# A change to a kernel

A Trainium2 kernel in Tile. Each change is traced through the code before it is run; then its result is given, and at the end why.

## The inputs

From the reference program:

~~~python
D_MODEL = 1024
BATCH = 1
SEQ = 256
DEPTH = 2
MEM_LEN = 256
HEAD_DIM = 64
LRU_WIDTH = 256
LRU_BLOCKS = 4
LRU_BLOCK = LRU_WIDTH // LRU_BLOCKS
CONV_WIDTH = 4
LRU_C = 8.0
FOX_HEADS = 8
FOX_WIDTH = FOX_HEADS * HEAD_DIM
RET_HEADS = 4
RET_WIDTH = RET_HEADS * HEAD_DIM
MIX_WIDTH = LRU_WIDTH + FOX_WIDTH + RET_WIDTH
SPLIT_SIZES = (LRU_WIDTH, LRU_WIDTH, FOX_WIDTH, FOX_WIDTH, FOX_WIDTH, FOX_HEADS, RET_WIDTH, RET_WIDTH, RET_WIDTH, RET_WIDTH)
IN_WIDTH = sum(SPLIT_SIZES)
CROSS_HEADS = 4
CROSS_HEAD_DIM = D_MODEL // CROSS_HEADS
D_FF = ((8 * D_MODEL + 3 * 256 - 1) // (3 * 256)) * 256
Q_BLOCK = 128
RET_CHUNK = 128
ROPE_THETA = 10000.0
EPS = 1e-6
NSA_HEADS = 8
NSA_KV_HEADS = 2
CMP_LEN = 32
CMP_STRIDE = 16
CMP_HIDDEN = 256
SLC_LEN = 64
SLC_TOPN = 16
NSA_WINDOW = 512
FORCE_SCORE = 1e4
SB_HEADS = 4
SWA_HEADS = 4
SWA_KV_HEADS = 2
SWA_WINDOW = 128
NUM_BUCKETS = 32
MAX_DISTANCE = 128
N_BIAS_HEADS = NSA_HEADS + SWA_HEADS
D_FF_2 = 2816
NORM_EPS = 1e-6
def setup_inputs(seed=0):
    out = dict(first_inputs(seed))
    for name, value in second_inputs(seed + 1).items():
        if name != "x":
            out[name + "_2"] = value
    return out
def setup_inputs(seed=0):
    import zlib
    import numpy as np
    out = dict(_drawn_inputs(seed))
    spreads = {}
    factors = {'post_mix_g': 2.709,
     'b_rg': 8.0,
     'b_ig': 8.0,
     'pre_cross_g': 3.152,
     'post_cross_g': 2.76,
     'pre_ffn_g': 2.673,
     'post_ffn_g': 3.909,
     'ffn1_norm_2': 8.0,
     'mix_norm_2': 8.0,
     'nsa_q_norm_2': 8.0,
     'nsa_k_norm_2': 8.0,
     'nsa_cmp_k_w1_2': 2.901,
     'nsa_cmp_k_w2_2': 2.865,
     'swa_q_norm_2': 8.0,
     'swa_k_norm_2': 8.0,
     'swa_sinks_2': 42.338,
     'ffn2_norm_2': 8.0}
    for name, (base, spread) in spreads.items():
        noise = np.random.default_rng([zlib.crc32(name.encode()), seed]).standard_normal(out[name].shape)
        drawn = base * np.exp(spread * noise) if base else spread * noise
        out[name] = __import__('jax').numpy.asarray(drawn.astype(out[name].dtype))
    for name, factor in factors.items():
        out[name] = (out[name] * factor).astype(out[name].dtype)
    return out
~~~

## The kernel

This version passes the check below. Parts that the changes do not touch are left out, as marked.

~~~python
import math
from contextlib import ExitStack, contextmanager
import concourse.bass as bass
import concourse.tile as tile
from concourse import mybir
from concourse._compat import with_exitstack
F32 = mybir.dt.float32
F32R = mybir.dt.float32r
BF16 = mybir.dt.bfloat16
I32 = mybir.dt.int32
AF = mybir.ActivationFunctionType
ALU = mybir.AluOpType
AX = mybir.AxisListType
PSUM = bass.MemoryType.PSUM
DRAM = bass.MemoryType.DRAM
DEPTH, D, S, P = 2, 1024, 256, 128
FF = 2816
EPS = 1e-6
NEG = -1e30
NPIECE = 6
NRAW = 3
PIECE = 1024
CHUNK = 2048
RET_HEADS = 4
TWO_PI = 2.0 * math.pi
C128 = {}
_o = 0
for _n, _w in (("ident", 128), ("anti", 128), ("ntri", 256), ("lneg", 128), ("causal", 128), ("decay", 1024),
               ("strict", 128), ("cmask", 30), ("cvalid", 30), ("kbd", 30), ("vbd", 8), ("freq", 32)):
    C128[_n] = (_o, _o + _w)
    _o += _w
C128_W = _o
C32 = {"rev": (0, 383), "fwd": (383, 383 + 480)}
PRM = 68
GAIN = {"cross": 36, "ffn": 44, "ffn1": 52, "ffn2": 60}
class Split:
# ... lines 37 to 43 stand in the diff
        self.products = self.end = 0.0
# ... lines 45 to 50 stand in the diff
    @contextmanager
    def pool(self, tc, bufs, **kw):
        with tc.tile_pool(bufs=bufs, **kw) as p:
            yield PacedPool(self, p, bufs)
    def idle(self, name):
        return max([self.read.get(name, 0.0)] + [t for _, _, t in self.written.get(name, ())])
    @staticmethod
    def span(a):
        row = a.ap[0][0] if a.ap else 1
        lo = a.offset % row if row else a.offset
        return a.tensor.name, lo, lo + 1 + sum((n - 1) * step for step, n in a.ap[1:])
    def there(self, a):
        name, lo, hi = self.span(a)
        return max([t for b, e, t in self.written.get(name, ()) if b < hi and lo < e], default=0.0)
    def op(self, name, op, args, kwargs):
        aps = [a for a in list(args) + list(kwargs.values()) if hasattr(a, "tensor")]
        if op == "preload_act_table_set":
            self.table = "ln"
            self.at[name] = max(self.at[name], self.products) + 1.3
        if not aps:
            return
        out, ins = aps[0], aps[1:]
        size = lambda a: math.prod(a.shape[1:])
        start = max([self.there(a) for a in ins] + [self.products])
        start = max(start, self.free.get(out.tensor.name, 0.0))
        if "dma" in op:
            start = self.at[name] = max(start, self.at[name])
            took = math.prod(out.shape) * 4 / 360e3
            self.loads = max(self.loads, self.products) + took
# ... lines 80 to 100 stand in the diff
                self.written[t] = [w for w in self.written.get(t, ()) if not (lo <= w[0] and w[1] <= hi)][-24:] + [(lo, hi, done)]
        for a in ins:
            self.read[a.tensor.name] = max(done, self.read.get(a.tensor.name, 0.0))
        self.end = max(self.end, done)
class PacedPool:
    def __init__(self, pace, pool, bufs):
        self.pace, self.pool, self.bufs, self.rings = pace, pool, bufs, {}
    def tile(self, shape, dtype, tag, name, bufs=None):
        t = self.pool.tile(shape, dtype, tag=tag, name=name, bufs=bufs) if bufs else self.pool.tile(shape, dtype, tag=tag, name=name)
        ring = self.rings.setdefault(tag, [])
        self.pace.free[t.tensor.name] = self.pace.idle(ring[-(bufs or self.bufs)]) if len(ring) >= (bufs or self.bufs) else 0.0
        ring.append(t.tensor.name)
        return t
class Paced:
    def __init__(self, pace, name, engine):
        self.pace, self.name, self.engine = pace, name, engine
    def __getattr__(self, op):
        f = getattr(self.engine, op)
        def call(*args, **kwargs):
            self.pace.op(self.name, op, args, kwargs)
            return f(*args, **kwargs)
        return call
class Weights:
    def __init__(self, nc, ctx, tc):
        self.nc = nc
        self.raw_pool = ctx.enter_context(nc.pool(tc, name="w_raw", bufs=NRAW))
        self.pool = ctx.enter_context(nc.pool(tc, name="w_split", bufs=NPIECE))
        self.chunks, self.pieces = [], []
        self.loaded = self.made = self.taken = self.done_n = 0
        self.limit = None
    def plan(self, ap, c0, c1, k0, k1, a_chunk, a_piece, split=True, gain=None, halves=0, beside=None):
        b = c1 - c0
        if halves:
            v = ap.rearrange("(g r d) n -> g d r n", g=2, r=halves)
        for k in range(k0, k1, a_chunk):
            a = min(a_chunk, k1 - k)
            ci = len(self.chunks)
            if halves:
                parts = [(slice(64 * g, 64 * g + 64), v[g][:, k : k + a, c0:c1]) for g in (0, 1)]
            else:
                parts = [(slice(0, P), ap[k * P : (k + a) * P, c0:c1].rearrange("(a p) n -> p a n", p=P))]
            parts = [(ps, slice(0, b), v_) for ps, v_ in parts]
            if beside is not None:
                parts.append((slice(0, P), slice(b, 2 * b), beside[k * P : (k + a) * P, c0:c1].rearrange("(a p) n -> p a n", p=P)))
            self.chunks.append((parts, a, b * (1 if beside is None else 2)))
            for j in range(0, a, a_piece):
                n = min(a_piece, a - j)
                self.pieces.append([ci, j, n, b * (1 if beside is None else 2), split, j + n >= a, None, list(range(k + j, k + j + n)), gain])
    def start(self, n):
        self.raw = {}
        for _ in range(n):
            self._load()
    def _load(self):
        if self.loaded >= len(self.chunks):
            return
        parts, a, b = self.chunks[self.loaded]
        t = self.raw_pool.tile([P, CHUNK], F32, tag="raw", name=f"raw{self.loaded}")
        v = t[:, : a * b].rearrange("p (a n) -> p a n", a=a)
        for ps, cs, ap in parts:
            self.nc.sync.dma_start(v[ps, :, cs], ap)
        self.raw[self.loaded] = v
        self.loaded += 1
    def _make_upto(self, n):
        end = self.nc.end
        self._split(min(n, len(self.pieces)))
        self.nc.end = end
    def _split(self, n):
        nc = self.nc
        while self.made < n:
            p = self.pieces[self.made]
            ci, j, a, b, split, last = p[:6]
            if ci >= self.loaded:
                return
            raw = self.raw[ci][:, j : j + a, :]
            if split:
                hi = self.pool.tile([P, PIECE], F32R, tag="hi", name=f"whi{self.made}")
                lo = self.pool.tile([P, PIECE], F32R, tag="lo", name=f"wlo{self.made}")
                if p[8] is None:
                    flat = raw.rearrange("p a n -> p (a n)")
                    nc.scalar.copy(hi[:, : a * b], flat)
# ... lines 181 to 195 left out
    def take(self):
# ... lines 197 to 199 left out
        assert self.made > i, "a piece is asked for before its buffers are free"
        return self.pieces[i][6] + (self.pieces[i][7], i)
    def refill(self):
        n = self.done_n + NPIECE - 1
        self._make_upto(n if self.limit is None else min(n, self.limit))
    def ahead(self):
        self._make_upto(self.done_n + NPIECE)
    def allow(self, n, full=False):
        self.limit = None if n is None else self.made + n
# ... lines 209 to 212 left out
    def done(self, i):
# ... lines 214 to 222 left out
def tile_two_blocks(ctx, tc, I, out):
# ... lines 224 to 260 left out
    def mm(ps, a, b, start, stop, beside=False):
        nc.beside = beside
        nc.tensor.matmul(ps, a, b, start=start, stop=stop)
        nc.beside = False
# ... lines 265 to 268 left out
    def until(t):
        if t > nc.products:
            yield t
    def pump(force=False):
        def step(item):
            sides.remove(item)
            nc.end = nc.products
# ... lines 276 to 279 left out
            item[1] = nc.end if r is True else r or 0.0
            item[2] = r is False
            sides.append(item)
            return r is not False
        moved = any([step(i) for i in list(sides) if i[2]])
        for _ in range(len(sides) + 1):
            ready = [i for i in sides if not i[2]]
            due = [i for i in ready if i[1] <= nc.products + 0.3 and aux_free() <= nc.products + 0.3]
            if due:
                step(due[0])
            elif force and ready and not moved:
                i = min(ready, key=lambda i: i[1])
                nc.products = max(nc.products, i[1], aux_free())
# ... lines 293 to 297 left out
    def finish(gen):
        while any(i[0] is gen for i in sides):
            pump(force=True)
    def two_aux():
        while max([nc.idle(a) for a in auxs[-2:]], default=0.0) > nc.products + 0.3:
            yield max(nc.idle(a) for a in auxs[-2:])
    def pairs(n, scores, rows, turned, out):
        at = {}
        for i in range(n + 2):
            if 1 <= i <= n:
                yield from until(at.pop(("scores", i - 1)))
                if rows:
                    rows(i - 1)
                    at["rows"] = nc.end
                    yield
            if i >= 2:
                yield from until(at.pop(("turned", i - 2)))
                yield from out(i - 2)
            if 1 <= i <= n:
                if rows:
                    yield from until(at.pop("rows"))
                yield from two_aux()
                turned(i - 1)
                at["turned", i - 1] = nc.end
                yield
            if i < n:
                yield from two_aux()
                scores(i)
                at["scores", i] = nc.end
                yield
    HALF = (slice(0, 64), slice(64, P))
    def pair_scores(q, k):
        pss = aux(), aux()
        for c, qs, ks in ((slice(0, P), slice(0, P), slice(0, P)), (slice(P, 384), slice(P, S), slice(0, S))):
            for u in (0, 1):
                mm(pss[u][:, c], q[HALF[u], qs], k[HALF[u], ks], True, True, beside=u > 0)
        return pss
    def pair_scores_T(q, k):
        pss = aux(), aux()
        for c, ks, qs in ((slice(0, S), slice(0, P), slice(0, S)), (slice(S, 384), slice(P, S), slice(P, S))):
            for u in (0, 1):
                mm(pss[u][:, c], k[HALF[u], ks], q[HALF[u], qs], True, True, beside=u > 0)
# ... lines 340 to 354 left out
    def pair_pv(dst, ws, vs, start=True, stop=True):
        for kt, (c0, c1, q0) in enumerate(((0, S, 0), (S, 384, P))):
            for u in (0, 1):
                mm(dst[HALF[u], q0:S], vs[u][:, kt, :], ws[u][:, c0:c1], start and kt == 0, stop and kt == 1, beside=u > 0)
# ... lines 359 to 362 left out
    def need(T, kt, t):
        while (kt, t) not in T.ready:
            assert pump(force=True), f"nothing makes k tile {kt} of token tile {t}"
    def drain():
        while pump(force=True):
# ... lines 368 to 382 left out
    def nat_blocks(T, blocks, skew=0, after=None):
# ... lines 384 to 389 left out
        for i, n, mk, cb, st in seq:
            if st is not None:
                cur = {"dst": None, "mk": mk}
            items.append((i, n, cb, cur))
        def run(item, piece, t):
            i, n, cb, st = item
            if st["dst"] is None:
                st["dst"] = st["mk"]()
            mm_nat(st["dst"][0], T, t, piece, i == 0, i == n - 1)
            if t == 1 and i == n - 1 and cb:
                nc.end = nc.products
# ... lines 401 to 408 left out
        for k, piece in enumerate(held):
            run(items[k], piece, 1)
            W.done(piece[3])
            pump()
        for k in range(len(held), len(items)):
# ... lines 414 to 417 left out
            W.done(piece[3])
# ... lines 419 to 424 left out
    def stat_block(T, npieces, ncb, cb, dst=None):
        a = dst if dst is not None else acc()
        for i in range(npieces):
# ... lines 428 to 441 left out
            W.done(idx)
            pump()
        nc.end = nc.products
# ... lines 445 to 448 left out
    def out_rows(kt_of, npieces, tail, chain, n_fill=0, both=False, head=0, late=None):
# ... lines 450 to 452 left out
        def get(i):
            hi, lo, kts, idx = W.take()
            T, base = kt_of(kts[0])
            return T, (hi, lo, [k - base for k in kts], idx), i == 0, i == npieces - 1
        def go(t, T, piece, first, last):
            mm_nat(dst, T, t, piece, first, last)
            if t == 1:
                W.done(piece[3])
        if head:
            some = [get(i) for i in range(head)]
# ... lines 463 to 468 left out
        for i in range(head, npieces - tail):
            s = get(i)
# ... lines 471 to 473 left out
        for i in range(npieces - tail, npieces):
            held.append(get(i))
# ... lines 476 to 479 left out
        upto = lambda c, at: any(p == at for p in c)
        post, nxt = chain.post is not None, chain.next
        direct = nxt and nxt.g is None
# ... lines 483 to 509 left out
        else:
            for i, _ in enumerate(fill_steps(n_fill)):
# ... lines 512 to 514 left out
                elif i == 1:
# ... lines 516 to 546 left out
    def squares(src, junk):
        ss = sm(2, "ss")
        for c in (0, 1):
            v = src[:, c * 512 : (c + 1) * 512]
            nc.scalar.activation(junk(c), v.rearrange("p (a n) -> p a n", a=4), AF.Square, scale=1.0 / 32.0, accum_out=ss[:, c : c + 1])
        return ss
    def rstd(ss, r=None):
        v = sm(1, "v")
        r = sm(1, "r") if r is None else r
# ... lines 556 to 573 left out
    class Norm:
        def __init__(self, g_row, T=None):
            self.g = None if g_row is None else gain(g_row)
            self.T = split_T() if T is None else T
# ... lines 578 to 580 left out
        def steps(self, t, src):
            h = gpool.tile([P, D], F32, tag="h", name=nm("h"))
            if self.g is None:
# ... lines 584 to 602 left out
        def late(self, at):
            for c in (0, 1):
                self.T.late[at + c] = lambda c=c: to_T(self.T, self.h[1][:, c * 512 :], 1, 4 * c, 4)
    class Chain:
        def __init__(self, post_row, scale, make_next):
            self.post = None if post_row is None else gain(post_row)
            self.scale = scale
            self.next = make_next()
        def steps(self, t, y):
            xt = x[:, t, :]
            halves = [slice(c * 512, (c + 1) * 512) for c in (0, 1)]
            if self.post is not None:
# ... lines 615 to 621 left out
            else:
                for cs in halves:
                    nc.vector.scalar_tensor_tensor(xt[:, cs], y[:, cs], self.scale, xt[:, cs], op0=ALU.mult, op1=ALU.add)
                    if self.next is None:
                        nc.sync.dma_start(out[0, t * P : (t + 1) * P, cs], xt[:, cs])
            if self.next is not None:
                yield from self.next.steps(t, xt)
    FBLOCKS = [(c, min(c + 512, FF)) for c in range(0, FF, 512)]
    def plan_ffn(g, u, d, gain):
        for c0, c1 in FBLOCKS:
# ... lines 632 to 634 left out
            else:
                W.plan(g, c0, c1, 0, 8, 4, 2, gain=gain, beside=u)
        W.plan(d, 0, D, 0, FF // P, 2, 1)
    def ffn(norm, chain_maker, n_fill, edge=0):
        T = norm.T
        with nc.pool(tc, name=nm("ffn"), bufs=2) as fp:
# ... lines 641 to 684 left out
            out_rows(lambda k: (A, 0), FF // P, 4 if n_fill or chain.post is None else 5, chain, n_fill)
# ... lines 686 to 702 left out
    def log1p_series(mk, t, n):
        z, z2, p = mk(), mk(), mk()
        nc.vector.tensor_scalar(z, t, 2.0, None, op0=ALU.add)
        nc.vector.reciprocal(z, z)
        nc.vector.tensor_mul(z, z, t)
        nc.vector.tensor_mul(z2, z, z)
        nc.vector.tensor_scalar(p, z2, 1.0 / 17, 1.0 / 15, op0=ALU.mult, op1=ALU.add)
        nc.vector.tensor_mul(p, p, z2)
        for c in (13, 11, 9, 7, 5, 3, 1):
            if c > 1:
                nc.vector.scalar_tensor_tensor(p, p, 1.0 / c, z2, op0=ALU.add, op1=ALU.mult)
            else:
                nc.vector.scalar_tensor_tensor(p, p, 1.0, z, op0=ALU.add, op1=ALU.mult)
        nc.vector.tensor_scalar(p, p, 2.0, None, op0=ALU.mult)
        return p
    lru_consts = []
    def make_lru_consts():
        out = cpool.tile([P, DEPTH, 8], F32, tag="lruc", name="lruc")
        mk = lambda: mem["pool"].tile([P, DEPTH, 2], F32, tag="sp", name=nm("sp"), bufs=6)
        pv = prm.rearrange("p (l c) -> p l c", l=DEPTH)
        e, m = mk(), mk()
        nc.scalar.activation(e, pv[:, :, 14:16], AF.Abs)
        nc.scalar.activation(e, e, AF.Exp, scale=-1.0)
        nc.vector.tensor_scalar(m, pv[:, :, 14:16], -1.0, 0.0, op0=ALU.mult, op1=ALU.max)
        nc.vector.tensor_scalar(out[:, :, 4:8], pv[:, :, 10:14], 0.5, None, op0=ALU.mult)
        yield True
        p = log1p_series(mk, e, 2)
        nc.vector.tensor_add(m, m, p)
        yield True
        nc.vector.tensor_scalar(out[:, :, 0:2], m, 4.0, None, op0=ALU.mult)
        nc.vector.tensor_scalar(out[:, :, 2:4], m, -4.0, None, op0=ALU.mult)
        lru_consts.append(out)
    def mixer1(l, T, cos, sin, next_maker):
        with nc.pool(tc, name=nm("mix1"), bufs=2) as mp:
            one = lambda shape, tag, dt=F32: mp.tile(shape, dt, tag=tag, name=nm(tag), bufs=1)
            M = split_T()
            causal = const(mp, "causal")
            ntri = mp.tile([P, S], F32, tag="dec", name=nm("ntri"))
            nc.sync.dma_start(ntri, cst[:, C128["ntri"][0] : C128["ntri"][1]])
            bd = one([P, 4, P], "bd")
            nc.gpsimd.memset(bd, 0.0)
            for g_, wn in enumerate(("w_rg", "w_ig")):
                for half in (0, 1):
                    nc.sync.dma_start(bd[half * 64 : half * 64 + 64, 2 * g_ : 2 * g_ + 2, half * 64 : half * 64 + 64],
                                      I[wn][l, half::2].rearrange("b i j -> i b j"))
            bf = bcast_row(mp, I["fox_b_f"][l], 8, "bf")
            flags = set()
            fv = one([P, 2, 512], "fv")
            rvg = one([P, 2, 512], "rvg")
            fkT, fqT = one([P, 4, S], "fkT"), one([P, 4, S], "fqT")
            cdram = dpool.tile([8, S], F32, tag="cdram", name=nm("cdram"), bufs=2)
            def fv_done(a):
                nc.scalar.copy(fv.rearrange("p t n -> p (t n)"), a)
            def rvg_done(a):
                nc.vector.tensor_copy(rvg.rearrange("p t n -> p (t n)"), a)
                flags.add("rvg")
            def forget(a):
                n = 16
                mk = lambda: mp.tile([P, 16], F32, tag="fgt", name=nm("fgt"), bufs=6)
                f, e, m = mk(), mk(), mk()
                v = lambda t_: t_.rearrange("p (t h) -> p t h", t=2)
                fT = mp.tile([P, S], F32, tag="dec", name=nm("fT"))[:8]
                nc.vector.tensor_copy(fT, a[:8, :S])
                yield True
                ps = aux()
                for t in (0, 1):
                    turn(ps[:, t * 8 : t * 8 + 8], fT[:, t * P : (t + 1) * P], ident[:8, :8])
                nc.vector.tensor_tensor(v(f), ps[:, :16].rearrange("p (t n) -> p t n", t=2),
                                        bf.rearrange("p (o h) -> p o h", o=1).to_broadcast([P, 2, 8]), op=ALU.add)
                nc.scalar.activation(e, f, AF.Abs)
                nc.scalar.activation(e, e, AF.Exp, scale=-1.0)
                nc.vector.tensor_scalar(m, f, 0.0, None, op0=ALU.min)
                yield True
                p = log1p_series(mk, e, n)
                nc.vector.tensor_sub(m, m, p)
                yield True
                ps = aux()
                lf = v(m)
                mm(ps[:8, :S], lf[:, 0, :], ntri, start=True, stop=False)
                mm(ps[:8, P:S], lf[:, 1, :], ntri[:, :P], start=False, stop=True)
                c = mp.tile([P, S], F32, tag="dec", name=nm("negc"))[:8]
                nc.vector.tensor_copy(c, ps[:8, :S])
                nc.sync.dma_start(cdram, c)
            def fox():
                nbs, sums, ri, sc, pt, ob = {}, {}, {}, {}, {}, {}
                def load_nb(h):
                    nb = nbs[h] = mp.tile([P, 384], F32, tag="nb", name=nm("nb"), bufs=3)
                    nc.scalar.dma_start(nb[:, P:384], cdram[h, :].partition_broadcast(P))
                    nc.gpsimd.tensor_tensor(nb[:, :P], nb[:, P : 2 * P], causal, op=ALU.add)
                    nc.gpsimd.tensor_tensor(nb[:, 2 * P :], nb[:, 2 * P :], causal, op=ALU.add)
                def scores(b):
                    if b:
                        load_nb(2 * b + 1)
                    pss = pair_scores(fqT[:, b, :], fkT[:, b, :])
                    sums[b] = sm(4, "fsum")
                    sc[b] = []
                    for u in (0, 1):
                        nb = nbs.pop(2 * b + u)
                        s = mp.tile([P, 384], F32, tag="sc", name=nm("sc"))
                        for t, (c0, c1) in enumerate(((0, P), (P, 384))):
                            ngm = sm(1, "ngm")
                            nc.vector.tensor_tensor_reduce(s[:, c0:c1], pss[u][:, c0:c1], nb[:, c0:c1], -1.0, 1e38, ALU.add, ALU.min, ngm)
                            nc.scalar.activation(s[:, c0:c1], s[:, c0:c1], AF.Exp, bias=ngm, scale=-1.0, accum_out=sums[b][:, 2 * u + t : 2 * u + t + 1])
                        sc[b].append(s)
                    if b < 3:
                        load_nb(2 * b + 2)
                def rows(b):
                    ri = sm(4, "fri")
                    nc.vector.reciprocal(ri, sums.pop(b))
                    pair_scale(sc[b], ri)
                def turned(b):
                    pt[b] = pair_turn(sc.pop(b), lambda: mp.tile([P, 384], F32, tag="pt", name=nm("pt")))
                def out_(b):
                    if b % 2 == 0:
                        ob[0] = obank()
                        yield from until(nc.free[ob[0].tensor.name])
                    pair_pv(ob[0][:, (b % 2) * S : (b % 2 + 1) * S], pt.pop(b), [fv[:, :, h * 64 : h * 64 + 64] for h in (2 * b, 2 * b + 1)])
                    if b % 2 == 1:
                        put_T(M, 1 + b, ob[0])
                load_nb(0)
                load_nb(1)
                yield
                yield from pairs(4, scores, rows, turned, out_)
            lxf = one([P, 2 * (3 + S)], "lxp")
            lxp = lxf.rearrange("p (b q) -> p b q", b=2)
            lys = one([P, 2, S], "lys")
            def lxly_done(a):
                nc.gpsimd.memset(lxp[:, :, 0:3], 0.0)
                nc.scalar.copy(lxp[:, :, 3:], a[:, :512].rearrange("p (b q) -> p b q", b=2))
                nc.vector.tensor_copy(lys.rearrange("p b q -> p (b q)"), a[:, 512:])
                side(lru())
            def lru():
                big = lambda tag: mp.tile([P, 2, S], F32, tag=tag, name=nm(tag), bufs=1)
                cv, thr, thi_, av = big("cv"), big("thr"), big("thi_"), big("av")
                th = lxf[:, : 2 * S].rearrange("p (b q) -> p b q", b=2)
                while not lru_consts:
                    yield False
                sp4, sp4n, hb = (lru_consts[0][:, l, c : c + n] for c, n in ((0, 2), (2, 2), (4, 4)))
                for b in (0, 1):
                    nc.vector.tensor_scalar(cv[:, b, :], lxp[:, b, 0:S], pcol(l, 4 * b), pcol(l, 8 + b), op0=ALU.mult, op1=ALU.add)
                    for j in (1, 2, 3):
                        nc.vector.scalar_tensor_tensor(cv[:, b, :], lxp[:, b, j : j + S], pcol(l, 4 * b + j), cv[:, b, :], op0=ALU.mult, op1=ALU.add)
                    yield True
                for g_, dst in ((0, thr), (1, thi_)):
                    ps = aux()
                    for b in (0, 1):
                        mm(ps[:, b * S : (b + 1) * S], bd[:, 2 * g_ + b, :], cv[:, b, :], start=True, stop=True)
                    for b in (0, 1):
                        nc.scalar.activation(dst[:, b, :], ps[:, b * S : (b + 1) * S], AF.Tanh, scale=0.5, bias=hb[:, 2 * g_ + b : 2 * g_ + b + 1])
                    yield True
                for b in (0, 1):
                    nc.scalar.activation(av[:, b, :], thr[:, b, :], AF.Exp, scale=sp4n[:, b : b + 1], bias=sp4n[:, b : b + 1])
                    nc.scalar.activation(th[:, b, :], thr[:, b, :], AF.Tanh, scale=sp4[:, b : b + 1], bias=sp4[:, b : b + 1])
                fl = lambda t_: t_.rearrange("p b q -> p (b q)")
                nc.gpsimd.tensor_tensor(fl(thr), fl(lys), fl(lys), op=ALU.mult)
                yield True
                nc.vector.tensor_scalar(fl(thr), fl(thr), 0.044715, 1.0, op0=ALU.mult, op1=ALU.add)
                nc.gpsimd.tensor_tensor(fl(thr), fl(thr), fl(lys), op=ALU.mult)
                nc.vector.scalar_tensor_tensor(fl(thi_), fl(thi_), 1.0, fl(cv), op0=ALU.add, op1=ALU.mult)
                nc.gpsimd.tensor_tensor(fl(cv), fl(av), fl(av), op=ALU.mult)
                yield True
                nc.scalar.activation(fl(thr), fl(thr), AF.Tanh, scale=math.sqrt(2.0 / math.pi))
                nc.vector.scalar_tensor_tensor(fl(th), fl(cv), 1.0, fl(th), op0=ALU.add, op1=ALU.mult)
                yield True
                nc.scalar.activation(fl(th), fl(th), AF.Sqrt)
                nc.vector.scalar_tensor_tensor(fl(lys), fl(thr), 1.0, fl(lys), op0=ALU.add, op1=ALU.mult)
                yield True
                nc.vector.scalar_tensor_tensor(fl(th), fl(thi_), 0.5, fl(th), op0=ALU.mult, op1=ALU.mult)
                for b in (0, 1):
                    nc.vector.tensor_tensor_scan(cv[:, b, :], av[:, b, :], th[:, b, :], 0.0, op0=ALU.mult, op1=ALU.add)
                yield True
                nc.vector.scalar_tensor_tensor(fl(cv), fl(lys), 0.5, fl(cv), op0=ALU.mult, op1=ALU.mult)
                put(M.hi[:, 0:2, :], M.lo[:, 0:2, :], cv)
                for kt in (0, 1):
                    for t in (0, 1):
                        M.ready.add((kt, t))
                flags.add("lru")
            rot = one([P, 2, 512], "rot")
            rqkT = one([P, 4, S], "rqkT")
            def rqk_done(a):
                tmp = []
                for t in (0, 1):
                    v = a[:, t * 512 : (t + 1) * 512].rearrange("p (g f) -> p g f", f=32)
                    xs = mp.tile([P, 16, 32], F32, tag="xs", name=nm("xs"), bufs=1)
                    ro = rot[:, t, :].rearrange("p (g f) -> p g f", f=32)
                    nc.vector.tensor_tensor(ro, v, cos[:, t : t + 1, :].to_broadcast([P, 16, 32]), op=ALU.mult)
                    nc.vector.tensor_tensor(xs, v, sin[:, t : t + 1, :].to_broadcast([P, 16, 32]), op=ALU.mult)
                    r2 = ro.rearrange("p (h s) f -> p h s f", s=2)
                    x2 = xs.rearrange("p (h s) f -> p h s f", s=2)
                    nc.gpsimd.tensor_tensor(r2[:, :, 0, :], r2[:, :, 0, :], x2[:, :, 1, :], op=ALU.subtract)
                    nc.gpsimd.tensor_tensor(r2[:, :, 1, :], r2[:, :, 1, :], x2[:, :, 0, :], op=ALU.add)
                side(ret())
            def load_decay(h):
                t = mp.tile([P, S], F32, tag="dec", name=nm("dec"))
                o = C128["decay"][0] + h * S
                nc.scalar.dma_start(t, cst[:, o : o + S])
                return t
            def ret():
                yield True
                ry, sg = (rot[:, t, :].rearrange("p (t n) -> p t n", t=2) for t in (0, 1))
                for t in (0, 1):
                    ps = aux()
# ... lines 905 to 909 left out
                ws, at = {}, {}
                for b in range(2 + 1):
                    if b >= 1:
                        if b == 1:
                            while "rvg" not in flags:
# ... lines 915 to 917 left out
                        yield from until(at.pop(b - 1))
# ... lines 919 to 921 left out
                    if b < 2:
# ... lines 923 to 929 left out
                        at[b] = nc.end
# ... lines 931 to 960 left out
            W.done(idx)
# ... lines 962 to 992 left out
    def fill_steps(n):
# ... lines 994 to 996 left out
        for l, kind, c in todo:
            if kind == "k" or c % 2 == 0:
                a = acc()
            for i in (0, 1):
# ... lines 1001 to 1016 left out
                W.done(idx)
# ... lines 1018 to 1021 left out
                elif i == 1 and c % 2 == 1:
# ... lines 1023 to 1043 left out
    def cross(l, norm, next_maker):
        T = norm.T
        with nc.pool(tc, name=nm("cross"), bufs=2) as mp:
# ... lines 1047 to 1058 left out
            def head(h, qT):
# ... lines 1060 to 1070 left out
                for t in (0, 1):
                    nc.scalar.activation(pr[:, t, :], ps[:, t * S : (t + 1) * S], AF.Exp, bias=ngm[:, t : t + 1], scale=norm.r[t], accum_out=sums[:, t : t + 1])
# ... lines 1073 to 1139 left out
    def bias_rows(bp):
# ... lines 1141 to 1146 left out
        yield nc.products + 12.0
# ... lines 1148 to 1167 left out
    def bias_squares(bp):
# ... lines 1169 to 1175 left out
        for h in range(0, 12, 2):
            if h + 2 < 12:
                load(h + 2)
            yield nc.products + (12.0 if h == 0 else 2.5)
# ... lines 1180 to 1205 left out
    def mixer2(l, T, next_maker):
        with nc.pool(tc, name=nm("mix2"), bufs=2) as mp:
# ... lines 1208 to 1242 left out
            def probs(ring, ps, bias, sum_, ngm, first=1e38):
                sc = r3[ring]()
                for t, (c0, c1, b) in enumerate(((0, P, bias[:, P:]), (P, 384, bias))):
                    nc.vector.tensor_tensor_reduce(sc[:, c0:c1], ps[:, c0:c1], b, -1.0, first, ALU.add, ALU.min, ngm[:, t : t + 1])
                    nc.scalar.activation(sc[:, c0:c1], sc[:, c0:c1], AF.Exp, bias=ngm[:, t : t + 1], scale=-1.0, accum_out=sum_[:, t : t + 1])
                return sc
            hold = {}
            def svwq_done(a):
                v = halves(a)
                nc.scalar.copy(sv, v[:, :, :S])
                hold["sv at"] = nc.end
# ... lines 1254 to 1263 left out
            def swa():
                while "wqk_ready" not in hold or "blocks" not in hold:
# ... lines 1266 to 1304 left out
                def out_(r):
                    if r == 0:
                        while "cmp" not in hold:
# ... lines 1308 to 1323 left out
            def sb():
# ... lines 1325 to 1348 left out
                def out_(b):
                    if b == 0:
                        while "wqk" not in hold:
                            yield False
                        yield from until(hold["sv at"])
# ... lines 1354 to 1425 left out
            def compress_mm():
                while "blocks" not in hold or "sb" not in hold:
# ... lines 1428 to 1431 left out
                for k in (0, 1):
                    for i in range(4):
                        w, _, kts, idx = W.take()
                        for j, kt in enumerate(kts):
                            mm(a[32 * j : 32 * j + 32, k * S : k * S + S], blocks[:, k, kt, :], w[:, j, :], i == 0, i == 3, beside=j > 0)
                        W.done(idx)
# ... lines 1438 to 1441 left out
            def nsa():
# ... lines 1443 to 1481 left out
                def out_(i):
# ... lines 1483 to 1488 left out
                    if i % 4 == 3:
                        while "pcT" not in hold:
# ... lines 1491 to 1495 left out
            def compress_attention(a):
# ... lines 1497 to 1533 left out
                nc.scalar.activation(kc[:30, 0, :], ps[:30, :64], AF.Square, scale=0.125, accum_out=ss[:30])
# ... lines 1535 to 1576 left out
            def gate_done(a):
                while "sb" not in hold:
# ... lines 1579 to 1589 left out
            def up(kt0, n, g0, first):
# ... lines 1591 to 1593 left out
                for t in (0, 1):
                    for i, (hi, lo, kts, idx) in enumerate(held):
                        mm_nat(dst, Y, t, (hi, lo, [kt0 + k for k in kts], idx), i == 0, i == n - 1)
                        if t == 1:
                            W.done(idx)
# ... lines 1599 to 1631 left out
    for ph, l in phases:
        if ph == "mixer1":
            plan_mixer1(l)
        elif ph == "cross":
            plan_cross(l)
        elif ph == "mixer2":
            plan_mixer2(l)
        elif ph == "ffn":
# ... lines 1640 to 1677 left out
    for i, (ph, l) in enumerate(phases):
        if ph == "mixer1":
            cur = mixer1(l, cur.T, cos, sin, maker(i)).next
        elif ph == "cross":
            cur = cross(l, cur, maker(i))
        elif ph == "ffn":
# ... lines 1684 to 1697 left out
def _constants():
# ... lines 1699 to 1722 left out
    put("freq", np.broadcast_to(np.float32(10000.0) ** (-np.arange(32, dtype=np.float32) / np.float32(32)), (P, 32)))
# ... lines 1724 to 1752 left out
def kernel(**inputs):
# ... lines 1754 to 1763 left out
    for name, a in data.items():
        arrays[f"in_{name}_dram"] = a
        args[name] = nc.dram_tensor(f"in_{name}_dram", a.shape, _mybir.dt.from_np(a.dtype), kind="ExternalInput").ap()
# ... lines 1767 to 1771 left out
~~~

## The check

Each version is built for the chip and then run in the instruction-level simulator with its race detector on. The run must end, and the outputs must be finite and agree with the reference within bounds. A version can fail by a data race, a semaphore race, a deadlock, NaN or inf, wrong values, a read of memory that it has not written, or a refusal by the build. The simulator fills memory that was never written with NaN and refuses most reads of bytes that still belong to an earlier tile. Tile gives a tile its slot at its first write; tiles of one tag take their slots in the order in which the code first writes them, while other ready work may be reordered; a deadlock over slots is found when the kernel is built. The race detector takes semaphore waits and drains, with what follows from them, as order. Queue order serves between TensorE's matmuls and transposes, except in the row-tile case below; on another engine it does not order a compute instruction's write after an earlier compute instruction's read, whatever the distance. It also counts as data races, when nothing orders them, two engines on one PSUM bank and 32-partition quadrant, reads included; two matmuls from different row tiles of one tiling mode into one bank and quadrant; and two Pool instructions in which different Q7 cores both read or both write the same 16 partitions, the cores being counted from each operand's start partition. A wait on an engine's compute instruction covers its earlier compute instructions. Most reads of SBUF or PSUM bytes last written under another tensor's name are refused, padding included.

## Change 1, to the kernel above

~~~diff
--- before.py
+++ after.py
@@ -37,7 +37,7 @@
     def __init__(self, hi, lo):
         self.hi, self.lo, self.ready, self.late = hi, lo, set(), {}
 class Pace:
-    FIXED = {"vector": (0.065, 1.045e-3), "scalar": (0.075, 0.86e-3), "gpsimd": (0.13, 2.15e-3)}
+    FIXED = {"vector": (0.15, 1.06e-3), "scalar": (0.14, 0.89e-3), "gpsimd": (0.25, 3.3e-3)}
     TABLES = {AF.Exp: ("exp", "ln"), AF.Tanh: ("exp",), AF.Ln: ("ln",), AF.Sin: ("sin",), AF.Sqrt: ("sqrt",), AF.Silu: ("silu",)}
     def __init__(self, nc):
         self.nc, self.table = nc, None
@@ -45,6 +45,7 @@
         self.at, self.written, self.read, self.free = {}, {}, {}, {}
         self.loads = 0.0
         self.beside = False
+        self.main = True
         for name in ("tensor", "vector", "scalar", "gpsimd", "sync"):
             self.at[name] = 0.0
             setattr(self, name, Paced(self, name, getattr(nc, name)))
@@ -80,21 +81,32 @@
             done = max(self.loads, start + took) + 1.5
         elif name == "tensor":
             moving = aps[2] if op == "matmul" else aps[0]
-            rate = 1 if moving.dtype == F32R else 2 if op == "transpose" else 4
-            self.products = start + (0.007 if self.beside else max(0.027, size(moving) * rate / 2400.0) + 0.004)
-            done = self.products + 0.1
+            main = moving.dtype == F32R
+            if op == "transpose":
+                took = 0.109
+            elif self.beside:
+                took = 0.007
+            elif main:
+                took = (size(moving) + 32) / 2400.0
+            else:
+                took = max(0.224, size(moving) * 4 / 2400.0)
+            self.products = start + took + (0.09 if main != self.main else 0.0)
+            self.main = main
+            done = self.products + 0.25
         else:
             fixed, each = self.FIXED[name]
             n = max(size(a) for a in aps)
             if kwargs.get("op") == ALU.pow:
-                fixed, each = 0.3, 0.165
+                fixed, each = 0.9, 0.165
             if name == "scalar" and op == "activation":
                 f = next((a for a in list(args) + list(kwargs.values()) if isinstance(a, AF)), None)
                 if f in self.TABLES and self.table not in self.TABLES[f]:
                     self.table = self.TABLES[f][0]
                     self.at[name] = max(start, self.at[name]) + 1.3
-            self.at[name] = max(start, self.at[name]) + (fixed + each * n) + (0.09 if kwargs.get("accum_out") is not None else 0.0)
-            done = self.at[name] + 0.1
+            if name == "scalar" and op == "activation":
+                fixed, each = 0.3, 0.8e-3
+            self.at[name] = max(start, self.at[name]) + (fixed + each * n) + (0.19 if kwargs.get("accum_out") is not None else 0.0)
+            done = self.at[name] + 0.15
         for a in [out, kwargs.get("accum_out")]:
             if a is not None:
                 t, lo, hi = self.span(a)
@@ -783,6 +795,7 @@
                 c = mp.tile([P, S], F32, tag="dec", name=nm("negc"))[:8]
                 nc.vector.tensor_copy(c, ps[:8, :S])
                 nc.sync.dma_start(cdram, c)
+                flags.add("cdram")
             def fox():
                 nbs, sums, ri, sc, pt, ob = {}, {}, {}, {}, {}, {}
                 def load_nb(h):
@@ -819,6 +832,8 @@
                     pair_pv(ob[0][:, (b % 2) * S : (b % 2 + 1) * S], pt.pop(b), [fv[:, :, h * 64 : h * 64 + 64] for h in (2 * b, 2 * b + 1)])
                     if b % 2 == 1:
                         put_T(M, 1 + b, ob[0])
+                while "cdram" not in flags:
+                    yield False
                 load_nb(0)
                 load_nb(1)
                 yield
~~~

### Trace

1. Hunks in order.
 - `Pace.FIXED`: larger fixed and per-element costs for vector, scalar and gpsimd. No buffer.
 - `Pace.__init__`: new field `self.main = True`.
 - `Pace.op`: new cost formulas for TensorE, for `pow`, for activations and for the completion latency. They write only `self.products`, `self.main`, `self.at` and `done`.
 - `forget`: `flags.add("cdram")` after the DMA that stores `c` to `cdram`.
 - `fox`: `while "cdram" not in flags: yield False` before `load_nb(0)` and `load_nb(1)`.
 - No tile, tag, shape, bank, index or semaphore is edited directly.

2. What can the cost model change? `Paced.call` runs `self.pace.op(...)` and then `return f(*args, **kwargs)` with unchanged arguments. The numbers feed `nc.products`, `nc.end`, `idle`, `free` and `there`. Among their readers are `until`, `pump`, `two_aux` and `fox`'s `until(nc.free[...])`. So every instruction keeps its operands; what can move is the order in which side generators emit, relative to the main stream and to one another. The risks are therefore a consumer traced before its producer, and a slot order that cannot be satisfied.

3. Is the new Python sound? `main = moving.dtype == F32R` uses `aps[2]` for a matmul, and `mm` passes `ps, a, b` before keywords, so three access patterns exist. For a transpose `aps[0]` is used, as before. `self.main` is set in `__init__` before the engine wrappers are built, so its first read is defined. A plain run: F32R with 512 columns gives (512+32)/2400 = 0.227; fp32 with 256 columns gives max(0.224, 0.427) = 0.427; a switch adds 0.09. `took` is set in all four branches, and in the DMA branch separately. An activation replaces `fixed, each` by 0.3 and 0.8e-3 after `n` exists. None of this raises an error.

4. Could larger times stall `pump` for ever? An item with time beyond `nc.products + 0.3` is skipped, but with `force` the branch `nc.products = max(nc.products, i[1], aux_free())` moves the clock to the earliest item. All costs are finite. `two_aux` loops while `idle > products + 0.3` and yields exactly that idle time, so one forced advance to it ends the loop unless other sides write those tiles, and each of those emits finite work. The tail of the forced branch is left out. The clock itself cannot lock the loop.

5. Can a weight piece be asked for too early under the new times? `_make_upto` and `refill` go by `done_n`, `limit` and `NPIECE`. No printed condition there reads a time; `_split` stops only on `self.made < n` and `ci >= self.loaded`. The assertion in `take` therefore sees the same counts in the main stream; the generator `compress_mm` takes pieces too. That one waits on `"blocks"` and `"sb"`. Its scheduling lines are left out.

6. The store to `cdram`. `forget` has three yields: after the copy into `fT`, after the turn and Exp, and after `log1p_series`. Its final stretch does the two matmuls, the copy and `nc.sync.dma_start(cdram, c)`. With the fixed cost more than doubled on VectorE, those yields come due later. Could `fox` now run `load_nb(0)` first? Without a flag it could: the trace would hold a read of unwritten DRAM, and no dependency could go from a later write to it. The added loop closes this, because the flag is set after the store is traced, in the same generator. Tile then sees a plain read after write on `cdram` and makes the load on the ScalarE queue wait for the full completion count of the SyncE one. That wait is needed: by the Trainium skill's DMA page, two DMAs are ordered only by the completion semaphore.

7. Can the new wait hang? `yield False` sets `item[2] = r is False`, and the item is retried at each `pump` through `for i in list(sides) if i[2]`. A retry returning False counts as not moved, so with `force and ready and not moved` other ready items run. `forget` itself waits on no flag and on no product of `fox`, so it is always ready. It ends with the flag set. `flags` is the local set made by `flags = set()` before both closures, and fresh for each layer, so a stale flag from layer 0 cannot pass layer 1. The line that registers `forget` is left out; `fox` reads `cdram` in any case, so `forget` must be traced somewhere.

8. `nb` ring, `bufs=3`. First: heads 0 and 1 loaded. scores(0) pops 0 and 1, then loads 2. scores(1) loads 3 into the second slot, pops 2 and 3, then loads 4. scores(3) loads 7 and ends with no further load. Each fourth tile replaces one whose last reader is already traced. The delay does not alter this.

9. Tag `dec`, two slots: `ntri`, then `fT`, `negc` and the `load_decay` tiles. Could pacing put a decay tile between `fT` and `negc`? Then decay 0 takes `fT`'s slot, and `ntri`'s is not free before the two `ntri` matmuls, traced later. Those depend by data on `m`, not on a decay tile, so the release may still come. `negc` would follow decay tiles, whose readers belong to `ret`. One cycle would be `ret` holding every aux slot while waiting for decay, with `forget`'s `aux()` behind it. How many aux slots exist and when `ret` calls `load_decay` are left out, so this stays a possible but unshown deadlock. `ret` starts only from `rqk_done`, a whole projection block.

10. Other consumers that a shift could expose. `lru` waits on `lru_consts`; `ret` waits on `"rvg"`; `swa` on `"wqk_ready"`, `"blocks"` and `"cmp"`; `sb` on `"wqk"` and `"sv at"`; `nsa` on `"pcT"`; k tiles go through `T.ready` and `need`. `fox` reads `fqT`, `fkT` and `fv` with no flag, and the place of `side(fox())` is left out. If it stands after those callbacks in the main stream, timing cannot move it before them, since callbacks such as `fv_done` are plain functions.

11. PSUM effects. `pss` in `scores` is read by `tensor_tensor_reduce` in the same step; `turned` also takes its aux tiles within one step. No aux tile in the printed `fox`, `lru` or `forget` spans a yield before its readers are traced, so a new interleaving cannot leave one without a reader. Interleaved sides use separate tiles, and Tile orders two engines on one bank. In `fox`, `ob[0]` spans b = 0 and 1, then 2 and 3; `fox` asks for its second bank only after `put_T`'s reads of the first are traced, so that request merely waits.

12. Weighing. Values are unchanged by construction, and the one producer-consumer pair in the printed code lacking a flag, `cdram`, now has one. The riskiest access is `load_nb(0)` reading `cdram[h, :]`, closed by `flags.add("cdram")` after the store. What remains is a slot deadlock on `dec` or aux under the new interleaving, or a missing flag in unseen lines. The forecast is a pass.

Verdict before the run: it passes the check (chance of passing: 77 in 100).

### Result

The version passed the check.

## Why change 1 passed

A near version produced NaN or inf:

~~~text
NonfiniteError: cdram_30_212 has 32768 nan elements, 100%
~~~

From that version to this one:

~~~diff
--- before.py
+++ after.py
@@ -796,4 +796,5 @@
                 nc.vector.tensor_copy(c, ps[:8, :S])
                 nc.sync.dma_start(cdram, c)
+                flags.add("cdram")
             def fox():
                 nbs, sums, ri, sc, pt, ob = {}, {}, {}, {}, {}, {}
@@ -832,4 +833,6 @@
                     if b % 2 == 1:
                         put_T(M, 1 + b, ob[0])
+                while "cdram" not in flags:
+                    yield False
                 load_nb(0)
                 load_nb(1)
~~~

The pacing numbers alter no operand, yet they decide when each side generator is traced. The weak place is `cdram`: `forget` reaches `nc.sync.dma_start(cdram, c)` only after three yields, while `fox` formerly went straight to `load_nb(0)`. Tile makes a read wait only for a write already traced before it. Now `flags.add("cdram")` follows the store, and `while "cdram" not in flags` holds `fox` back, so `cdram[h, :]` is read after a traced write. The Trainium skill's DMA page says that queues do not order such DMAs and that the full completion semaphore does; Tile can add that wait once the store comes first in the trace.

The near version differs only by lacking these lines. Its message names `cdram_30_212` with 32768 NaN elements, 100%. `cdram` holds 8 × 256 = 2048 values, but one row broadcast to 128 partitions is 128 × 256 = 32768. The access is therefore likely one `partition_broadcast(P)` load, probably that of head 0, on memory never written. The kernel above, with the old costs and no flag, passes the check, while the near version, with the new costs and no flag, fails; so the new costs moved the load in `fox` ahead of the store.

On a chip. No chip run of this version is shown, and a pass in the simulator leaves that open.

The trace in hindsight. The forecast was right. Step 6 decided it, and the NaN run supports its account; step 7 rightly found that the flag is per layer and that `forget` waits on no flag.
Step 8 is false in "loads 3 into the second slot": with `bufs=3`, the ring places heads 0, 1, 2 in three slots and head 3 reuses the first; its safety argument stands.
Step 12 is false in "the one producer-consumer pair in the printed code lacking a flag": `fqT`, `fkT` and `fv` have none either, as step 10 notes.
Step 10 on `side(fox())`, step 7 on the registration of `forget`, and step 9 on aux slots and decay loads rested on left-out lines. The pass settles the `dec` and aux deadlock doubt for this build.

To carry over. When a change alters the costs that decide when generators are traced, check for each buffer passed between two generators, DRAM included, that a flag set after the traced write, or a `finish` of the writing generator, holds back the read, and that the writer cannot depend on the waiter.
